# A change to a kernel

A Trainium2 kernel in raw Bass. Each change is traced through the code before it is run; then its result is given, and at the end why.

## The inputs

From the reference program:

~~~python
D_MODEL = 1024
BATCH = 1
SEQ = 256
DEPTH = 2
HALF = D_MODEL // 2
HGRN_HEADS = 4
HGRN_DIM = HALF // HGRN_HEADS
HGRN_CHUNK = 64
FOX_HEADS = 8
FOX_DIM = HALF // FOX_HEADS
LRU_WIDTH = HALF
LRU_BLOCKS = 8
LRU_BLOCK_DIM = LRU_WIDTH // LRU_BLOCKS
LRU_C = 8.0
CONV_WIDTH = 4
SB_HEADS = 8
SB_DIM = HALF // SB_HEADS
Q_BLOCK = 128
D_FF = -(-8 * D_MODEL // (3 * 256)) * 256
N_EVEN = (DEPTH + 1) // 2
N_ODD = DEPTH // 2
ALPHA = (2 * DEPTH) ** 0.25
BETA = (8 * DEPTH) ** -0.25
EVEN_IN = 7 * HALF + FOX_HEADS
ODD_IN = 2 * LRU_WIDTH + 3 * HALF
EPS = 1e-5
N_EVEN_2 = (DEPTH + 1) // 2
N_ODD_2 = DEPTH // 2
EPS_2 = 1e-6
NEG = -1e30
TINY = 1e-30
D_FF_2 = 2816
NUM_BUCKETS = 32
MAX_DISTANCE = 2048
N_BIAS_COLS = 16
MLA_HEADS = 8
MLA_Q_RANK = 256
MLA_KV_RANK = 128
MLA_NOPE = 64
MLA_ROPE = 32
MLA_V = 64
MLA_QK_DIM = MLA_NOPE + MLA_ROPE
ROPE_THETA = 10000.0
DIL_PATTERNS = ((128, 1), (512, 4), (2048, 16))
DIL_HEADS_PER_GROUP = 4
DIL_HEAD_DIM = 64
DIL_BIAS_COL0 = 0
def setup_inputs(seed=0):
    out = dict(first_inputs(seed))
    for name, value in second_inputs(seed + 1).items():
        if name != "x":
            out[name + "_2"] = value
    return out
def setup_inputs(seed=0):
    import zlib
    import numpy as np
    out = dict(_drawn_inputs(seed))
    spreads = {}
    factors = {'ev_fox_bf': 64.0,
     'hgrn_lb': 5.408,
     'ev_hgrn_norm_g': 8.0,
     'od_conv_b': 3.952,
     'od_gate_a_b': 8.0,
     'od_gate_x_b': 8.0,
     'mla_q_a_norm_2': 7.171,
     'mla_kv_a_norm_2': 4.145,
     'mla_q_norm_2': 6.943,
     'mla_k_norm_2': 7.062,
     'dil_q_norm_2': 8.0,
     'dil_k_norm_2': 8.0,
     'swa_q_norm_2': 8.0,
     'swa_k_norm_2': 8.0,
     'swa_sinks_2': 200.0,
     'nsa_q_norm_2': 8.0,
     'nsa_k_norm_2': 8.0,
     'nsa_cmp_pos_2': 3.539,
     'ffn2_norm_2': 3.333}
    for name, (base, spread) in spreads.items():
        noise = np.random.default_rng([zlib.crc32(name.encode()), seed]).standard_normal(out[name].shape)
        drawn = base * np.exp(spread * noise) if base else spread * noise
        out[name] = __import__('jax').numpy.asarray(drawn.astype(out[name].dtype))
    for name, factor in factors.items():
        out[name] = (out[name] * factor).astype(out[name].dtype)
    return out
~~~

## The kernel

This version passes the check below. Parts that the changes do not touch are left out, as marked.

~~~python
from contextlib import ExitStack
from dataclasses import dataclass
import numpy as np
import concourse.bass as bass
from concourse import mybir
F32 = mybir.dt.float32
F32R = mybir.dt.float32r
ALU = mybir.AluOpType
ACT = mybir.ActivationFunctionType
AX = mybir.AxisListType
P = 128
S = 256
TT = S // P
D = 1024
KD = D // P
HALF = D // 2
NH = HALF // P
D_FF = 2816
FT = D_FF // P
ALPHA = 4 ** 0.25
EPS_LN = 1e-5
EPS_RMS = 1e-6
NEG = -1e30
FLT_MAX = 3.0e38
SLOTS = 4
# ... lines 26 to 33 left out
HD = 64
MLA_H, MLA_NOPE, MLA_ROPE = 8, 64, 32
MLA_QK = MLA_NOPE + MLA_ROPE
N_CMP, CMP_STRIDE, CMP_LEN = 15, 16, 32
class Mark:
    def __init__(self, nc, name):
        self.sem = nc.alloc_semaphore(name)
        self.at = 0
    def after(self, n):
        return self.sem, self.at + n
    def passed(self, n):
        self.at += n
# ... lines 46 to 53 left out
class Steps:
    def __init__(self, nc, name):
        self.sem = nc.alloc_semaphore(name)
        self.n = 0
    def done(self, eng, ins):
        self.n += 1
        ins.then_inc(self.sem, 1)
        eng.wait_ge(self.sem, self.n)
# ... lines 62 to 66 left out
class Core:
    def __init__(self, nc, w, out):
        self.nc, self.w, self.out = nc, w, out
        sb = nc.alloc_sbuf_tensor
        self.ident = sb("ident", [P, P], F32)
        self.ones = sb("ones", [P, S], F32)
        self.causal = sb("causal", [P, S], F32)
# ... lines 74 to 77 left out
        self.act_hi, self.act_lo = self.act_both[:, :, 0, :], self.act_both[:, :, 1, :]
# ... lines 79 to 83 left out
        self.spare = sb("gains_and_squares", [P, 3, D], F32)
# ... lines 85 to 90 left out
        self.bias_dram = nc.dram_tensor("bias_rows_dram", (28, 3 * P), F32).ap()
        self.ps = nc.alloc_psum_tensor("banks", [P, 8, BANK], F32)
        self.diag = sb("diag_rrms", [P, TT, P], F32)
        self.eps = sb("eps", [P, 2], F32)
        self.fox_bias = sb("fox_bias", [8, 1], F32)
        self.loaded = Mark(nc, "loaded")
        self.x_loaded = Mark(nc, "x_loaded")
        self.params_loaded = Mark(nc, "params_loaded")
# ... lines 99 to 102 left out
        self.split_ready = Mark(nc, "split_ready")
        self.acc_done = Mark(nc, "acc_done")
        self.rows_ready = Mark(nc, "rows_ready")
        self.consts_ready = Mark(nc, "consts_ready")
# ... lines 107 to 119 left out
        self.product_copied = Mark(nc, "product_copied")
# ... lines 121 to 130 left out
        self.flipped = Mark(nc, "flipped")
        self.flip_copied = Mark(nc, "flip_copied")
# ... lines 133 to 137 left out
        self.act_b = Mark(nc, "act_b")
# ... lines 139 to 148 left out
        self.mix_ready = Mark(nc, "mix_ready")
        self.fox_ready = Mark(nc, "fox_ready")
# ... lines 151 to 157 left out
        self.part_used = nc.alloc_semaphore("part_used")
# ... lines 159 to 163 left out
        self.parts, self.part0, self.next_hi, self.next_lo = [], {}, 0, 0
# ... lines 165 to 167 left out
    def plan_weights(self):
# ... lines 169 to 179 left out
        def columns(name, mat, k, width, order=None):
            self.first[name], self.part0[name] = len(self.items), len(self.parts)
            for b in order or range(-(-width // BANK)):
# ... lines 183 to 187 left out
                src = mat[:, c:c + n].rearrange("(k p) n -> p k n", p=P)
# ... lines 189 to 249 left out
        _, k, w = self.parts[n].raw.shape
        return self.ring_hi[self.parts[n].slot][:, 0:k * w].rearrange("p (k n) -> p k n", k=k)
    def lo(self, n):
        _, k, w = self.parts[n].raw.shape
        return self.ring_lo[self.parts[n].slot][:, 0:k * w].rearrange("p (k n) -> p k n", k=k)
    def split_hi(self, act, until):
        for n in range(self.next_hi, until):
# ... lines 257 to 261 left out
            if part.last_in_slot >= 0:
                act.wait_ge(self.part_used, part.last_in_slot + 1)
            act.activation(self.hi(n), part.raw, ACT.Copy).then_inc(self.part_hi, 1)
        self.next_hi = max(self.next_hi, until)
    def split_lo(self, dve, until):
        for n in range(self.next_lo, until):
            part = self.parts[n]
            dve.wait_ge(self.part_hi, n + 1)
            dve.tensor_tensor(self.lo(n), part.raw, self.hi(n).bitcast(F32), ALU.subtract).then_inc(self.part_split, 1)
# ... lines 271 to 277 left out
    def load_weights(self, sp, until):
        while self.issued < min(until, len(self.items)):
            j = self.issued
            if j >= SLOTS:
                sp.wait_ge(self.weights_used, j - SLOTS + 1)
            for g, (dst, src) in enumerate(self.items[j]):
                sp.dma_start(dst, src).then_inc(self.weights_in[j % SLOTS] if j else self.first_in[g], 16)
            self.issued += 1
# ... lines 286 to 296 left out
GAIN_AT = {name: i for i, name in enumerate(HEAD_GAINS)}
LN_AT = {"ln_g": len(HEAD_GAINS), "ln_b": len(HEAD_GAINS) + 4 * KD}
N_ROWS2 = LN_AT["ln_b"] + 4 * KD
def flat_rows(ap):
    s = ap.shape
    if len(s) == 1:
        return ap.rearrange("(r c) -> r c", c=P)
    if len(s) == 2:
        return ap.rearrange("a (r c) -> (a r) c", c=P)
# ... lines 306 to 359 stand in the diff
    loads.append((k.small[:], w["const_small"]))
    for i, name in enumerate(HEAD_GAINS):
        src = w["nsa_k_norm_2"][0, int(name[-1]):int(name[-1]) + 1, :] if name.startswith("nsa_k") else w[name]
        loads += [(rows2[i:i + 1, half * HD:half * HD + HD], src) for half in range(2)]
    loads.append((k.fox_bias[:], w["ev_fox_bf"].rearrange("a h -> h a")))
    for name, row in LN_AT.items():
        loads.append((rows2[row:row + 4 * KD, :], flat_rows(w[name])))
    rb = w["rel_bias_2"]
    loads += [(table, w["const_bias_tables"]), (rel[0:32, 0:12], rb[:, 0:12]), (rel[0:32, 12:20], rb[:, 0:8]),
              (rel[0:32, 20:28], rb[:, 8:16]), (rel[32:32 + MASK_SETS, :], w["const_bias_sets"])]
    return loads
def parameter_columns(k, pe, rows, rows2, table, rel, bias):
    pe.wait_ge(*k.params_loaded.after(0))
    pe.transpose(k.ps[:, 4, 0:N_ROWS], rows[0:N_ROWS, :], k.ident[0:N_ROWS, 0:N_ROWS])
    pe.transpose(k.ps[:, 5, 0:N_ROWS2], rows2[0:N_ROWS2, :], k.ident[0:N_ROWS2, 0:N_ROWS2])
    pe.matmul(k.ps[0:BIAS_HEADS, 6, 0:3 * P], rel, table, start=True, stop=True).then_inc(k.pe_c.sem, 1)
def copy_parameters(k, dve, bias):
    dve.wait_ge(*k.pe_c.after(1))
    dve.tensor_copy(bias, k.ps[0:BIAS_HEADS, 6, 0:3 * P]).then_inc(k.dve_c.sem, 1)
# ... lines 379 to 381 left out
    for _ in range(n):
        pe.matmul(k.ps[:, bank, 0:S], k.ones[:, 0:P], k.ones[:], start=True, stop=True)
def load_gains(k, block, layer_norm, gains, free=()):
    k.gains = gains
    @block.sync
    def _(sp):
        i, j = layer_norm
        if k.finished.at:
            sp.wait_ge(*k.finished.after(0))
        for mark in free:
            sp.wait_ge(*mark)
        for n, name in enumerate(("ln_g", "ln_b")):
            row = k.w[name][i, j:j + 1, :]
            sp.dma_start(gains[:, n], row.to_broadcast([P, D])).then_inc(k.gains_loaded.sem, 16)
    k.gains_loaded.passed(32)
def norm(k, block, residual, layer_norm=None, rms=None, rows=False):
    ps, x, st = k.ps, k.x, k.st
# ... lines 399 to 406 left out
    banks = (2, 3, 6, 7)
# ... lines 408 to 512 left out
    def _(pe):
        for t in (1, 0):
# ... lines 515 to 520 left out
            for m, q in enumerate((0, 4, 1, 5, 2, 6, 3, 7)):
                c = S * (q // 4) + P * t
                ins = pe.transpose(ps[:, banks[q % 4], c:c + P], x[:, t, P * q:P * q + P], k.ident[:])
                if m % 2 and t == 0:
                    ins.then_inc(k.flipped.sem, 1)
# ... lines 526 to 531 left out
    ready = [k.split_ready.after(q + 1) for q in range(KD)]
# ... lines 533 to 542 left out
        ins = dve.tensor_tensor(k.x[:, t], k.x[:, t], k.gb[:, op], (ALU.mult, ALU.add)[op])
# ... lines 544 to 551 left out
    def _(dve):
        for t in (1, 0):
            acc = k.ps[:, 2 * t:2 * t + 2, :].rearrange("p b n -> p (b n)")
            dve.wait_ge(*k.acc[t])
            dve.scalar_tensor_tensor(out=k.x[:, t], in0=acc, scalar=scale[:, t:t + 1], in1=k.x[:, t],
                                     op0=ALU.mult, op1=ALU.add).then_inc(k.normed_ready.sem, 1)
    @block.sync
    def _(sp):
        for t in (1, 0):
            sp.wait_ge(*k.normed_ready.after(2 - t))
            sp.dma_start(k.out[0, P * t:P * t + P, :], k.x[:, t]).then_inc(k.stored.sem, 16)
        sp.wait_ge(*k.stored.after(16 * TT))
    k.normed_ready.passed(TT)
    k.stored.passed(16 * TT)
def split_products(pe, out, left, right, start, stop, **more):
    pe.matmul(out, left[0], right[0], start=start, stop=False, **more)
# ... lines 568 to 579 stand in the diff
    if late:
        load_gains(k, block, enter["layer_norm"], k.gb)
    done = [0]
    for kind, dst, width in pieces:
# ... lines 584 to 587 left out
    def _(act):
        def copy_results(i):
            kind, dst, width = pieces[i]
            for n in range(done[i + 1] - done[i]):
                if n == 0:
                    act.wait_ge(k.part_used, n0 + per * (i + 1))
# ... lines 594 to 598 left out
                else:
                    rows, tiles = min(P, width), -(-min(S, width) // P)
                    act.activation(dst(n), ps[0:rows, bank(i, n), 0:S * tiles].rearrange("p (m s) -> p m s", m=tiles),
                                   ACT.Copy, scale=factors[i] if factors else 1.0).then_inc(k.product_copied.sem, 1)
        for i in range(len(pieces)):
            for g in range(per):
                k.split_hi(act, n0 + per * i + g + 1)
                if g == per - 1 and i:
                    copy_results(i - 1)
# ... lines 608 to 613 stand in the diff
    @block.vector
    def _(dve):
        for m in range(per * len(pieces)):
            k.split_lo(dve, n0 + m + 1)
            if late and m in finish_at:
                finish_norm(k, dve, finish_at.index(m))
# ... lines 620 to 625 stand in the diff
            if i >= 2:
                pe.wait_ge(*k.product_copied.after(done[i - 1]))
            for g in range(per):
                n = n0 + per * i + g
                wh, wl = k.hi(n), k.lo(n)
                pe.wait_ge(k.part_split, n + 1)
                for e in range(2):
                    q = 2 * g + e
                    start, stop = q == 0, q == kt - 1
                    if i == 0 and ready:
                        pe.wait_ge(*ready[q])
# ... lines 637 to 648 left out
                ins.then_inc(k.part_used, 1)
# ... lines 650 to 652 left out
    def _(sp):
        for dst, src in loads:
            sp.dma_start(dst, src).then_inc(k.params_loaded.sem, 16)
        k.load_weights(sp, first + len(pieces) + SLOTS)
    k.product_copied.passed(done[-1])
    k.finished.passed(late)
class OutProduct:
    def __init__(self, k, name, kt):
        self.k, self.kt = k, kt
        self.first, self.n0 = k.first[name], k.part0[name]
        self.parts = kt
        self.n1 = self.n0 + kt
# ... lines 665 to 689 left out
        def _(sp):
            k.load_weights(sp, self.first + 2 + SLOTS)
# ... lines 692 to 696 left out
    def _(act):
        k.split_hi(act, out.n1 + 2)
    @block.vector
    def _(dve):
        k.split_lo(dve, out.n1 + 2)
    @block.tensor
    def _(pe):
        for m in range(out.parts - 2):
            out.part(pe, m)
        out.last_parts(pe)
    out.weights(block)
def feed_forward(k, block, name, enter, gains=None, ahead=RING, then="sqrt_and_others"):
    ps, nc = k.ps, k.nc
    first, n0 = k.first[name], k.part0[name]
    n1 = n0 + 2 * FT
# ... lines 712 to 715 left out
    ready, half_r = norm(k, block, **enter)
# ... lines 717 to 721 left out
    with ExitStack() as ctx:
        def sb(part, shape, dt):
            return ctx.enter_context(nc.sbuf_tensor(f"{name}_{part}", shape, dt))
# ... lines 725 to 933 left out
def softmax_attention(k, softmaxes, first_tile, base=None, fill=(0, 0, 0)):
    nc, ps = k.nc, k.ps
    M, G = len(softmaxes), len(softmaxes[0]["units"])
# ... lines 937 to 940 left out
    base = base or (lambda p: None)
# ... lines 942 to 945 left out
    with ExitStack() as ctx:
        def sb(name, shape):
            return ctx.enter_context(nc.sbuf_tensor(f"att{k.uid()}_{name}", shape, F32))
        spare = k.spare[:].rearrange("p r n -> p (r n)")
# ... lines 950 to 952 left out
        nmax_u, rows = sb("nmax_u", [P, M, TT, G]), sb("rows", [P, M, TT, G])
        nmax, den, fac, esink = (sb(n, [P, M, TT]) for n in ("nmax", "den", "fac", "esink"))
        block = ctx.enter_context(nc.Block())
# ... lines 956 to 1068 left out
        def _(pool):
            for m in range(M):
                pool.wait_ge(*k.dve_a.after(m + 1))
                if m >= DIAGS:
                    pool.wait_ge(*k.probs_flipped.after(G * (m - DIAGS + 1)))
                pool.tensor_tensor(diag[:, m % DIAGS], bc(k.ident[:], 1, TT), bc(fac[:, m, :], 2, P), ALU.mult)\
                    .then_inc(k.pool_a.sem, 1)
        @block.scalar
        def _(act):
            def exponentials(m):
# ... lines 1079 to 1083 left out
                for u in range(G):
# ... lines 1085 to 1087 left out
                    for t in range(TT):
                        a, b = blocks[t]
                        ins = act.activation(probs[:, n % DEPTH, a:b], logits[:, n % DEPTH, a:b], ACT.Exp,
                                             bias=top[:, t:t + 1], scale=-1.0, accum_out=rows[:, m, t, u:u + 1])
# ... lines 1092 to 1107 left out
class Attention:
    def __init__(self, k, ctx, pairs, first_tile, base=None, banks=(4, 5, 6, 7), started=(), values_in=None):
        self.k, self.pairs, self.first_tile = k, pairs, first_tile
        self.base = base or (lambda tile: None)
        self.banks, self.started, self.values_in = banks, started, values_in
# ... lines 1113 to 1118 left out
        M, G = self.M, self.G
        def sb(name, shape):
            return ctx.enter_context(k.nc.sbuf_tensor(f"att{k.uid()}_{name}", shape, F32))
        self.probs = sb("probs", [P, self.DEPTH, 3 * P])
        self.probs_T = k.spare[:].rearrange("p r n -> p (r n)").rearrange("p (r j n) -> p r j n", r=self.RING_T, j=2)
        self.nmax_u, self.rows = sb("nmax_u", [P, M, 2, TT, G]), sb("rows", [P, M, 2, TT, G])
# ... lines 1125 to 1134 left out
    def mixed(self, tile):
# ... lines 1136 to 1203 left out
    def vector(self, dve, i):
# ... lines 1205 to 1231 left out
        def factors(m):
# ... lines 1233 to 1310 left out
    def passed(self):
        k, duos, M = self.k, self.duos, self.M
        for mark, n in ((k.scores_ready, duos), (k.heads_ready, duos), (k.logits_ready, 2 * duos),
                        (k.probs_flipped, 2 * duos), (k.pool_a, 2 * duos), (k.probs_T_ready, duos), (k.act_a, duos),
                        (k.probs_ready, M), (k.dve_a, M), (k.dve_b, sum(not self.plain(m) for m in range(M)))):
            mark.passed(n)
        tiles = self.pairs[-1]["tile"] + 1
        k.act_b.passed(tiles)
        k.heads_done.passed(tiles)
def attend(k, block, att, out=None, parts_at=None, split_at=None, other_tiles=None):
    def tile_waits(pe, m):
        for tile in (m // 2 * 2, m // 2 * 2 + 1):
            if tile >= att.first_tile and tile - att.first_tile <= att.pairs[-1]["tile"]:
                pe.wait_ge(*k.heads_done.after(tile - att.first_tile + 1))
# ... lines 1325 to 1327 left out
    def _(pool):
        att.scale(pool)
    @block.tensor
    def _(pe):
        for i in range(att.steps):
            att.tensor(pe, i)
            for m in (parts_at or {}).get(i, ()):
                tile_waits(pe, m)
                out.part(pe, m)
        if out:
            tile_waits(pe, out.parts - 1)
            out.last_parts(pe)
    @block.vector
    def _(dve):
        for i in range(att.steps):
            att.vector(dve, i)
            if i in (split_at or {}):
                k.split_lo(dve, out.n0 + split_at[i])
    @block.scalar
    def _(act):
        for i in range(att.steps):
            att.scalar(act, i)
            if i in (split_at or {}):
                k.split_hi(act, out.n0 + split_at[i])
    att.passed()
# ... lines 1353 to 1357 left out
class Hgrn:
    DIFF = {10: 0, 11: 1, 13: 2, 14: 3, 16: 4, 17: 5, 19: 6, 20: 7}
    EXP = {11: 0, 12: 1, 14: 2, 15: 3, 17: 4, 18: 5, 20: 6, 21: 7}
# ... lines 1361 to 1369 stand in the diff
        self.B = k.xn[:, 1, :].rearrange("p (h s) -> p h s", h=H)
        self.X = sb("levels", [P, self.BUFS, H * S])
        self.sT = sb("scores_T", [P, H, 3, P])
        self.lbs, self.lb, self.oml, self.top, self.tot = (
            k.spare[:, 2, c:c + n] for c, n in ((128, 12), (140, 4), (144, 4), (148, 4), (152, 4)))
        self.ng = k.spare[:, 2, 0:P]
        self.o2, self.sil = (k.spare[:, i, :].rearrange("p (t n) -> p t n", t=TT) for i in range(2))
# ... lines 1377 to 1379 left out
        self.mixed = k.xn[:, :, 0:HALF]
    def heads(self, ap):
        return ap.rearrange("p t (h n) -> p (t h) n", h=self.H)
    def half(self, ap, i, second):
# ... lines 1384 to 1389 left out
    def start(self, block):
        k, w = self.k, self.k.w
        @block.sync
        def _(sp):
            sp.dma_start(self.masks, w["const_hgrn_masks"]).then_inc(k.loaded.sem, 16)
            sp.dma_start(self.ng, w["ev_hgrn_norm_g"].to_broadcast([P, P])).then_inc(k.loaded.sem, 16)
            k.load_weights(sp, SLOTS + 1)
            sp.wait_ge(*k.dve_c.after(1))
            sp.dma_start(k.bias_dram, self.params["bias"]).then_inc(k.bias_stored.sem, 16)
# ... lines 1399 to 1414 left out
    def tensor(self, pe, m):
        k, ps, H = self.k, self.k.ps, self.H
# ... lines 1417 to 1441 left out
        if m == 22:
            pe.wait_ge(*k.level_kept.after(len(LEVELS) + 1))
            for t in range(TT):
                for h in range(H):
                    for s in range(t + 1):
# ... lines 1447 to 1452 stand in the diff
            act.wait_ge(*k.dve_a.after(1))
            act.activation(self.lbs, self.lbs, ACT.Exp).then_inc(k.act_a.sem, 1)
            act.wait_ge(*k.product_copied.after(2))
            act.activation(self.key, self.z, ACT.Sigmoid, scale=-1.0).then_inc(k.act_a.sem, 1)
# ... lines 1457 to 1460 left out
        if m in self.EXP:
# ... lines 1462 to 1464 left out
            act.activation(self.half(x, i, 0), self.half(x, i, 0), ACT.Exp, scale=-1.0)
            act.activation(self.half(x, i, 1), self.half(x, i, 1), ACT.Exp).then_inc(k.level_exp.sem, 1)
# ... lines 1467 to 1470 left out
            act.wait_ge(*k.pe_b.after(1))
            act.wait_ge(*k.bias_stored.after(16))
            act.activation(self.o2, self.o, ACT.Square).then_inc(k.act_a.sem, 1)
# ... lines 1474 to 1479 stand in the diff
            copy_parameters(k, dve, self.params["bias"])
            row = k.cols[:, PARAM_AT["hgrn_lb"]:PARAM_AT["hgrn_lb"] + 12]
            k.dve.done(dve, dve.tensor_tensor(self.top, row[:, 0:4], row[:, 4:8], ALU.max))
            k.dve.done(dve, dve.tensor_tensor(self.top, self.top, row[:, 8:12], ALU.max))
            dve.tensor_tensor(self.lbs.rearrange("p (r c) -> p r c", r=3), row.rearrange("p (r c) -> p r c", r=3),
                              bc(self.top, 1, 3), ALU.subtract).then_inc(k.dve_a.sem, 1)
# ... lines 1486 to 1505 left out
        if m in self.DIFF:
# ... lines 1507 to 1511 left out
            dve.tensor_tensor(self.level(i).rearrange("p (r c) -> p r c", c=2 * c), pairs,
                              pairs[:, :, c - 1:c].to_broadcast([P, H * S // (2 * c), 2 * c]),
                              ALU.subtract).then_inc(k.level_diff.sem, 1)
# ... lines 1515 to 1531 left out
        if m == 28:
            dve.wait_ge(*k.act_a.after(6))
# ... lines 1534 to 1566 stand in the diff
                                  k.act_hi[:, n:n + 2].bitcast(F32), ALU.subtract).then_inc(k.split_ready.sem, 1)
    def passed(self):
        k, N = self.k, len(LEVELS)
        for mark, n in ((k.loaded, 32), (k.act_a, 7), (k.dve_a, 4), (k.dve_c, 1), (k.pe_b, 1), (k.pe_c, 1),
                        (k.pool_a, 1), (k.pool_b, 1), (k.level_diff, N), (k.level_exp, N), (k.level_scaled, N),
                        (k.level_made, N + 1), (k.level_kept, N + 1), (k.mix_ready, 1), (k.flipped, 2),
                        (k.flip_copied, 2)):
            mark.passed(n)
        ready = k.split_ready.after(2)
        k.split_ready.passed(2)
        return ready
def log_sigmoid_parts(k, act, dve_mark, act_mark, x, a, n):
    k.act.done(act, act.activation(a, x, ACT.Abs))
    k.act.done(act, act.activation(a, a, ACT.Exp, scale=-1.0))
    return act.activation(a, a, ACT.Ln, bias=1.0)
class Fox:
    H = 8
    def __init__(self, k, ctx, q, key, v, f, c):
        self.k, self.q, self.key, self.v, self.f, self.c = k, q, key, v, f, c
        self.one = ctx.enter_context(k.nc.sbuf_tensor("fox_one_hot", [self.H, self.H, P], F32))
        self.lf = k.r_rows[0:self.H, :]
    def start(self, block):
        k, H = self.k, self.H
        @block.gpsimd
        def _(pool):
            pool.tensor_copy(self.one[:], k.ident[0:H, 0:H].unsqueeze(2).to_broadcast([H, H, P]))\
                .then_inc(k.fox_ready.sem, 1)
# ... lines 1594 to 1600 stand in the diff
            act.preload_act_table_set("natural_log_exp_and_others")
            act.wait_ge(*k.params_loaded.after(0))
# ... lines 1603 to 1617 stand in the diff
                    v=lambda s: self.v[:, s, HD * h:HD * h + HD], bias=self.k.causal,
                    extra=(self.one[:, h, :], self.c))
class Side:
    def __init__(self, *parts):
        self.parts = parts
    def tensor(self, pe, m):
        for x in self.parts:
            x.tensor(pe, m)
    def scalar(self, act, m):
        for x in self.parts:
            x.scalar(act, m)
# ... lines 1629 to 1635 stand in the diff
        fox = Fox(k, ctx, qb, kb, vb, fb, c)
        def feature(dst):
            return "feature", lambda m: dst[:, 2 * m:2 * m + 2, :], HALF
# ... lines 1639 to 1653 stand in the diff
        k.fox_ready.passed(2)
# ... lines 1655 to 1661 stand in the diff
        self.k, self.gr, self.a, self.u, self.r, self.ig = k, gr, a, u, r, ig
        def sb(name, shape):
            return ctx.enter_context(k.nc.sbuf_tensor(f"lru_{name}", shape, F32))
        self.pad = sb("padded", [P, NH, S + 3])
        self.xc, self.th, self.g3 = (sb(n, [P, NH, S]) for n in ("xc", "th", "g3"))
        self.wa, self.wx = sb("wa", [P, NH, HD]), sb("wx", [P, NH, HD])
        self.sp8, self.sl = sb("sp8", [P, NH]), sb("sl", [P, NH])
        self.col = {n: k.cols[:, PARAM_AT[n]:PARAM_AT[n] + 4] for n in
                    ("od_conv_b", "od_gate_a_b", "od_gate_x_b", "od_lru_lambda")}
    def loads(self, block, n0):
        k, w = self.k, self.k.w
        @block.sync
        def _(sp):
            sp.wait_ge(k.part_used, n0 + 1)
            sp.dma_start(self.wa[:], w["od_gate_a_w"][0].rearrange("(t n) i j -> (n i) t j", n=2)).then_inc(k.loaded.sem, 16)
            sp.dma_start(self.wx[:], w["od_gate_x_w"][0].rearrange("(t n) i j -> (n i) t j", n=2)).then_inc(k.loaded.sem, 16)
        @block.gpsimd
        def _(pool):
            pool.wait_ge(k.part_used, n0 + 1)
            pool.memset(self.pad[:, :, 0:3], 0.0).then_inc(k.pool_a.sem, 1)
    def gate(self, n):
        return self.k.ps[:, 4 + n % 4, S * (n // 4):S * (n // 4) + S]
    def tensor(self, pe, m):
# ... lines 1685 to 1690 left out
        for n in range(4) if m == 8 else range(4, 8):
            t, mat = n // 2, (self.wx if n % 2 else self.wa)
            if n >= 4:
                pe.wait_ge(*k.act_b.after(n - 3))
            for b in range(2):
                rows = slice(HD * b, HD * b + HD)
                ins = pe.matmul(self.gate(n)[rows, :], mat[rows, t, :], self.xc[rows, t, :], start=True, stop=True)
            ins.then_inc(k.pe_a.sem, 1)
    def scalar(self, act, m):
# ... lines 1700 to 1703 left out
        if m in (12, 14):
            for n in range(4) if m == 12 else range(4, 8):
                t, which = n // 2, n % 2
                act.wait_ge(*k.pe_a.after(n + 1))
                act.activation((self.ig if which else self.r)[:, t, :], self.gate(n), ACT.Sigmoid,
                               bias=self.col["od_gate_x_b" if which else "od_gate_a_b"][:, t:t + 1])\
# ... lines 1710 to 1775 left out
    def end(self, block, read):
        k, g3 = self.k, self.g3
        @block.scalar
        def _(act):
            act.wait_ge(*read)
            act.wait_ge(*k.dve_b.after(4))
            act.activation(k.act_hi[:, 0:NH, :], g3[:], ACT.Copy).then_inc(k.act_b.sem, 1)
        @block.vector
        def _(dve):
            dve.wait_ge(*k.act_b.after(3 * NH + 4))
            dve.tensor_tensor(k.act_lo[:, 0:NH, :], g3[:], k.act_hi[:, 0:NH, :].bitcast(F32), ALU.subtract)\
               .then_inc(k.dve_b.sem, 1)
# ... lines 1788 to 1793 left out
        ready = k.dve_b.after(5)
        k.dve_b.passed(5)
        return ready
def stick_masks(k, block, minus, shut, tri, n0):
    @block.gpsimd
    def _(pool):
# ... lines 1800 to 1803 left out
        for c in (0, 2 * P):
            for buf, fill in ((minus, 0.0), (shut, NEG)):
                pool.affine_select(out=buf[:, c:c + P], in_=buf[:, c:c + P], compare_op=ALU.is_gt, fill=fill,
                                   base=0, pattern=[[1, P]], channel_multiplier=-1)
        pool.affine_select(out=tri[:], in_=tri[:], compare_op=ALU.is_ge, fill=0.0, base=0,
                           pattern=[[-1, P]], channel_multiplier=1).then_inc(k.pool_b.sem, 1)
def stick_breaking(k, block, dead, q, key, v, minus, shut, tri, out, lru_ready):
    nc, ps = k.nc, k.ps
    H = 8
# ... lines 1813 to 1820 left out
    def mixed(pair):
        return ps[:, 7, S * (pair % 2):S * (pair % 2) + S]
    @block.tensor
    def _(pe):
        def rows(h):
# ... lines 1826 to 1892 left out
    def _(dve):
# ... lines 1894 to 1907 left out
        def finish(pair):
            dve.wait_ge(*k.act_b.after(pair + 1))
            dve.tensor_tensor(k.act_lo[:, NH + pair], mixed(pair),
                              k.act_hi[:, NH + pair].bitcast(F32), ALU.subtract).then_inc(k.heads_done.sem, 1)
# ... lines 1912 to 1926 left out
def odd_layer(k, block, enter):
    with ExitStack() as ctx:
        def sb(name, shape):
            return ctx.enter_context(k.nc.sbuf_tensor(f"od_{name}", shape, F32))
# ... lines 1931 to 1933 left out
        n0 = k.part0["od_in"]
        def feature(dst, at=0):
# ... lines 1936 to 1938 left out
        product(k, block, "od_in", KD, [feature(lru.pad, 3), feature(gr), feature(qd), feature(kd),
                                        ("token", lambda t: vd[:, t, :], HALF)], enter, then=None,
                factors=[1.0, 1.0, HD ** -0.5, 1.0, 1.0], side=lru, finish_at=(13, 15))
        out = OutProduct(k, "od_out", KD)
        ready = lru.end(block, (k.part_used, out.n0))
        stick_breaking(k, block, lru.th[:].rearrange("p a b -> p (a b)"), qd, kd, vd, minus, shut, tri, out, ready)
        out.weights(block)
def new_stage(k):
    stage = ExitStack()
    k.open_ring(stage)
    return stage, stage.enter_context(k.nc.Block())
# ... lines 1950 to 1958 stand in the diff
    return stage, block
DELTA = np.arange(3 * P) - (P - 1)
MASK_SETS = 5
BIAS_HEADS = 12 + 8 + 8
def bias_tables():
# ... lines 1964 to 1968 left out
    causal = DELTA >= 0
# ... lines 1970 to 1976 left out
def small_tables():
# ... lines 1978 to 1981 left out
    end = np.arange(16) * CMP_STRIDE + CMP_LEN - 1
# ... lines 1983 to 1991 left out
def load_bias(k, eng, dst, first, n):
    eng.wait_ge(*k.bias_stored.after(16))
    src = bass.AP(k.bias_dram.tensor, first * 3 * P, [[1, P], [3 * P, n], [1, S]])
    eng.dma_start(dst, src).then_inc(k.bias_loaded.sem, 16)
# ... lines 1996 to 1998 left out
def mla(k, z):
    nc, ps, w = k.nc, k.ps, k.w
    H, QK = MLA_H, MLA_QK
    with ExitStack() as ctx:
        def sb(name, shape):
            return ctx.enter_context(nc.sbuf_tensor(f"mla_{name}", shape, F32))
        qT, kT = sb("qT", [QK, H, S]), sb("kT", [QK, H, S])
        kv = sb("kv", [P, TT, H, P])
        with ExitStack() as inner:
            def sbi(name, shape):
                return inner.enter_context(nc.sbuf_tensor(f"mla_{name}", shape, F32))
# ... lines 2010 to 2020 left out
                def _(sp):
                    sp.dma_start(gains[:, 0], w["mla_q_norm_2"].to_broadcast([P, QK])).then_inc(k.loaded.sem, 16)
                    sp.dma_start(gains[:, 1], w["mla_k_norm_2"].to_broadcast([P, QK])).then_inc(k.loaded.sem, 16)
                @block.scalar
                def _(act):
                    for t in range(TT):
                        for i, (a, b) in enumerate(lat):
                            act.activation(cn[:, t, a:b], z[:, t, a:b], ACT.Square,
                                           scale=(b - a) ** -0.5, accum_out=ss[:, 2 * t + i:2 * t + i + 1])\
                               .then_inc(k.act_a.sem, 1)
                    act.wait_ge(*k.dve_a.after(1))
                    act.activation(ss[:], ss[:], ACT.Sqrt).then_inc(k.act_a.sem, 1)
# ... lines 2033 to 2049 left out
                def _(pe):
                    keep_warm(k, pe, 10, 7)
                    pe.wait_ge(*k.dve_a.after(2))
                    for m in range(3):
                        for t in range(TT):
                            ins = pe.transpose(ps[:, m, P * t:P * t + P], cn[:, t, P * m:P * m + P], k.ident[:])
                        ins.then_inc(k.pe_a.sem, 1)
# ... lines 2057 to 2078 left out
                def _(dve):
                    for t in range(TT):
                        if t == 0:
                            dve.wait_ge(*k.pe_a.after(1))
                        else:
                            dve.wait_ge(k.weights_used, j + 1)
                        q = qk[:, 0, t].rearrange("p h d -> p (h d)")
                        dve.tensor_copy(q[:, 0:BANK], ps[:, 4 * t, :])
                        dve.tensor_copy(q[:, BANK:768], ps[:, 4 * t + 1, 0:256])
                @block.scalar
                def _(act):
                    for t in range(TT):
                        if t == 0:
                            act.wait_ge(*k.pe_a.after(1))
                        else:
                            act.wait_ge(k.weights_used, j + 1)
                        act.activation(kv[:, t], ps[:, 4 * t + 2:4 * t + 4, :].rearrange("p b (h d) -> p (b h) d", d=P),
                                       ACT.Copy)
                @block.gpsimd
                def _(pool):
                    for t in range(TT):
                        pool.tensor_copy(qk[:, 1, t, :, MLA_NOPE:QK], bc(z[:, t, 384:416], 1, H))
                @block.sync
                def _(sp):
                    k.load_weights(sp, j + 1 + SLOTS)
# ... lines 2104 to 2115 left out
            with nc.Block() as block:
                @block.gpsimd
                def _(pool):
                    k.pool.done(pool, pool.tensor_copy(qk[:, 1, :, :, 0:MLA_NOPE], kv[:, :, :, 0:MLA_NOPE]))
                    pool.sem_inc(k.pool_a.sem, 1)
                    pool.wait_ge(*k.dve_a.after(2))
                    rotary(k, pool, k.pool, 1)
                    pool.sem_inc(k.pool_a.sem, 1)
                @block.scalar
                def _(act):
# ... lines 2126 to 2130 left out
                    for n in range(2 * H // 2):
                        which, m = n // (H // 2), n % (H // 2)
                        act.wait_ge(*k.pe_a.after(n + 1))
                        dst = (kT if which else qT)[:, 2 * m:2 * m + 2, :]
# ... lines 2135 to 2177 left out
def norm_and_flip(k, name, src, n_blocks, q_blocks, dst, tiles, gates=None):
    nc, ps = k.nc, k.ps
    B = n_blocks
    with ExitStack() as ctx:
        def sb(part, shape):
            return ctx.enter_context(nc.sbuf_tensor(f"{name}_{part}", shape, F32))
# ... lines 2184 to 2294 left out
            def _(dve):
                dve.wait_ge(*k.bias_loaded.after(16))
# ... lines 2297 to 2306 left out
    z, bias = k.layer_views((TT, 2720), (12, S))
    @block.sync
    def _(sp):
        sp.wait_ge(*k.acc[0])
        load_bias(k, sp, bias[:], 0, 12)
# ... lines 2312 to 2319 left out
def compressed(k, z, zT, q_tile, gate, vblk, prT):
    nc, ps, w = k.nc, k.ps, k.w
    G, H, C, GC = 2, 8, N_CMP, 2 * N_CMP
    small = k.small
    j = k.first["cmp_w1"]
    with ExitStack() as ctx:
        def sb(name, shape):
            return ctx.enter_context(nc.sbuf_tensor(f"cmp_{name}", shape, F32))
# ... lines 2328 to 2337 left out
            def _(sp):
                sp.dma_start(w2[:], w["nsa_cmp_w2_2"][0].rearrange("a p d -> p a d")).then_inc(k.loaded.sem, 16)
                k.load_weights(sp, j + 1 + SLOTS)
# ... lines 2341 to 2462 left out
def sparse_layer(k, stage, block, enter):
    nc, w = k.nc, k.w
    assert S // 64 <= 16
    with ExitStack() as ctx:
        def sb(name, shape):
            return ctx.enter_context(nc.sbuf_tensor(f"cd_{name}", shape, F32))
        z, bias = k.layer_views([TT, 2072], [16, S])
# ... lines 2470 to 2475 left out
        def _(sp):
            sp.wait_ge(*k.acc[0])
            load_bias(k, sp, bias[:], 12, 16)
            sp.dma_start(sink[:, 0, :], w["swa_sinks_2"].to_broadcast([P, 8])).then_inc(k.bias_loaded.sem, 16)
# ... lines 2480 to 2483 left out
            def _(dve):
                dve.wait_ge(*k.bias_loaded.after(32))
                dve.tensor_scalar(sink[:, 1, :], sink[:, 0, :], -1.0, None, ALU.mult)
# ... lines 2487 to 2505 left out
        H = 8
# ... lines 2507 to 2543 left out
    stage, block = first_block(k)
# ... lines 2545 to 2560 left out
~~~

## The check

Each version is built for the chip and then run in the instruction-level simulator with its race detector on. The run must end, and the outputs must be finite and agree with the reference within bounds. A version can fail by a data race, a semaphore race, a deadlock, NaN or inf, wrong values, a read of memory that it has not written, or a refusal by the build. The simulator fills memory that was never written with NaN and refuses most reads of bytes that still belong to an earlier tile.

## Change 1, to the kernel above

~~~diff
--- before.py
+++ after.py
@@ -306,54 +306,59 @@
     if len(s) == 3:
         return ap.rearrange("a b (r c) -> (a b r) c", c=P)
     return ap.rearrange("a b (r l) c -> (a b r) (l c)", l=2)
-def begin(k, loads):
-    nc, w, ps = k.nc, k.w, k.ps
-    with nc.Block() as block:
-        @block.sync
-        def _(sp):
+def begin(k, block, loads):
+    w, ps = k.w, k.ps
+    @block.sync
+    def _(sp):
+        for t in range(TT):
+            sp.dma_start(k.x[:, t], w["x"][0, P * t:P * t + P, :]).then_inc(k.x_loaded.sem, 16)
+        half = len(loads) // 2
+        for j, group in enumerate((loads[:half], loads[half:])):
+            k.load_weights(sp, j + 1)
+            for dst, src in group:
+                sp.dma_start(dst, src).then_inc(k.params_loaded.sem, 16)
+        k.load_weights(sp, 3)
+    @block.scalar
+    def _(act):
+        for q in range(0, KD, 2):
+            act.wait_ge(*k.flipped.after(q // 2 + 1))
+            act.activation(k.act_hi[:, q:q + 2], ps[:, 4 + q // 2, :], ACT.Copy).then_inc(k.flip_copied.sem, 1)
+    @block.gpsimd
+    def _(pool):
+        k.pool.done(pool, pool.memset(k.ident[:], 0.0))
+        pool.affine_select(out=k.ident[:], in_=k.ident[:], compare_op=ALU.not_equal, fill=1.0, base=0,
+                           pattern=[[-1, P]], channel_multiplier=1).then_inc(k.consts_ready.sem, 1)
+        pool.memset(k.ones[:], 1.0)
+        k.pool.done(pool, pool.memset(k.causal[:], 0.0))
+        pool.affine_select(out=k.causal[:], in_=k.causal[:], compare_op=ALU.is_ge, fill=NEG, base=P,
+                           pattern=[[-1, S]], channel_multiplier=1).then_inc(k.consts_ready.sem, 1)
+    @block.tensor
+    def _(pe):
+        pe.wait_ge(*k.consts_ready.after(1))
+        pe.wait_ge(*k.x_loaded.after(16 * TT))
+        for q in range(KD):
             for t in range(TT):
-                sp.dma_start(k.x[:, t], w["x"][0, P * t:P * t + P, :]).then_inc(k.x_loaded.sem, 16)
-            k.load_weights(sp, 2)
-            for dst, src in loads:
-                sp.dma_start(dst, src).then_inc(k.params_loaded.sem, 16)
-            k.load_weights(sp, SLOTS)
-        @block.scalar
-        def _(act):
-            for q in range(0, KD, 2):
-                act.wait_ge(*k.flipped.after(q // 2 + 1))
-                act.activation(k.act_hi[:, q:q + 2], ps[:, 4 + q // 2, :], ACT.Copy).then_inc(k.flip_copied.sem, 1)
-        @block.gpsimd
-        def _(pool):
-            k.pool.done(pool, pool.memset(k.ident[:], 0.0))
-            pool.affine_select(out=k.ident[:], in_=k.ident[:], compare_op=ALU.not_equal, fill=1.0, base=0,
-                               pattern=[[-1, P]], channel_multiplier=1).then_inc(k.consts_ready.sem, 1)
-            pool.memset(k.ones[:], 1.0)
-            k.pool.done(pool, pool.memset(k.causal[:], 0.0))
-            pool.affine_select(out=k.causal[:], in_=k.causal[:], compare_op=ALU.is_ge, fill=NEG, base=P,
-                               pattern=[[-1, S]], channel_multiplier=1)
-        @block.tensor
-        def _(pe):
-            pe.wait_ge(*k.consts_ready.after(1))
-            pe.wait_ge(*k.x_loaded.after(16 * TT))
-            for q in range(KD):
-                for t in range(TT):
-                    c = S * (q % 2) + P * t
-                    ins = pe.transpose(ps[:, 4 + q // 2, c:c + P], k.x[:, t, P * q:P * q + P], k.ident[:])
-                if q % 2:
-                    ins.then_inc(k.flipped.sem, 1)
-        @block.vector
-        def _(dve):
-            dve.memset(k.eps[:, 0:1], EPS_LN)
-            dve.memset(k.eps[:, 1:2], EPS_RMS)
-            for q in range(0, KD, 2):
-                dve.wait_ge(*k.flip_copied.after(q // 2 + 1))
-                dve.tensor_tensor(k.act_lo[:, q:q + 2], ps[:, 4 + q // 2, :].rearrange("p (q s) -> p q s", q=2),
-                                  k.act_hi[:, q:q + 2].bitcast(F32), ALU.subtract)
+                c = S * (q % 2) + P * t
+                ins = pe.transpose(ps[:, 4 + q // 2, c:c + P], k.x[:, t, P * q:P * q + P], k.ident[:])
+            if q % 2:
+                ins.then_inc(k.flipped.sem, 1)
+    @block.vector
+    def _(dve):
+        dve.memset(k.eps[:, 0:1], EPS_LN)
+        dve.memset(k.eps[:, 1:2], EPS_RMS)
+        for q in range(0, KD, 2):
+            dve.wait_ge(*k.flip_copied.after(q // 2 + 1))
+            dve.tensor_tensor(k.act_lo[:, q:q + 2], ps[:, 4 + q // 2, :].rearrange("p (q s) -> p q s", q=2),
+                              k.act_hi[:, q:q + 2].bitcast(F32), ALU.subtract).then_inc(k.split_ready.sem, 1)
+        dve.wait_ge(*k.consts_ready.after(2))
     k.x_loaded.passed(16 * TT)
     k.params_loaded.passed(16 * len(loads))
-    k.consts_ready.passed(1)
+    k.consts_ready.passed(2)
     k.flipped.passed(KD // 2)
     k.flip_copied.passed(KD // 2)
+    ready = [k.split_ready.after(q // 2 + 1) for q in range(KD)]
+    k.split_ready.passed(KD // 2)
+    return ready
 def param_loads(k, rows, rows2, table, rel):
     w = k.w
     loads = [(rows[PARAM_AT[name]:PARAM_AT[name] + n, :], flat_rows(w[name])) for name, n in PARAM_ROWS]
@@ -568,12 +573,11 @@
     pe.matmul(out, left[0], right[1], start=False, stop=False, **more)
     return pe.matmul(out, left[1], right[0], start=False, stop=stop, **more)
 def product(k, block, name, kt, pieces, enter=None, ahead=2, then="sqrt_and_others", loads=(), scaled=False,
-            factors=None, side=None, finish_at=(11, 13)):
+            factors=None, side=None, finish_at=(11, 13), ready=None):
     ps = k.ps
     first, n0 = k.first[name], k.part0[name]
     per = kt // 2
     n1 = n0 + per * len(pieces)
-    ready = None
     if enter:
         ready, _ = norm(k, block, **enter)
     late = bool(enter) and k.unfinished
@@ -608,6 +612,8 @@
                 if side:
                     side.scalar(act, per * i + g)
         k.split_hi(act, n1 + ahead)
+        if side:
+            side.scalar(act, n1 - n0)
         copy_results(len(pieces) - 1)
         if then:
             act.preload_act_table_set(then)
@@ -620,6 +626,8 @@
             if side:
                 side.vector(dve, m)
         k.split_lo(dve, n1 + min(ahead, 2))
+        if side:
+            side.vector(dve, n1 - n0)
     @block.tensor
     def _(pe):
         for i, (kind, dst, width) in enumerate(pieces):
@@ -1361,9 +1369,10 @@
     ROUND = {9: 0, 10: 1, 11: 2, 13: 3, 14: 4, 16: 5, 17: 6, 19: 7, 20: 8}
     KEEP = {13: 0, 14: 1, 15: 2, 17: 3, 18: 4, 20: 5, 21: 6, 23: 7, 24: 8}
     BUFS = 3
-    def __init__(self, k, ctx, q, z, v, g, key, params):
+    def __init__(self, k, ctx, q, z, v, g, key, params, read):
         self.k, self.q, self.z, self.v, self.g, self.key, self.params = k, q, z, v, g, key, params
         H = self.H = HGRN_HEADS
+        self.read = read
         def sb(name, shape):
             return ctx.enter_context(k.nc.sbuf_tensor(f"hgrn_{name}", shape, F32))
         self.masks = k.xn[:, 0, :].rearrange("p (l n) -> p l n", n=P)
@@ -1447,6 +1456,14 @@
                         ins = pe.matmul(self.o[:, t, P * h:P * h + P], self.sT[:, h, t + s, :],
                                         self.v[:, s, P * h:P * h + P], start=s == 0, stop=s == t)
             ins.then_inc(k.pe_b.sem, 1)
+        if m == 30:
+            pe.wait_ge(*k.mix_ready.after(1))
+            for n in range(NH):
+                for t in range(TT):
+                    c = S * (n % 2) + P * t
+                    ins = pe.transpose(ps[:, 4 + n // 2, c:c + P], self.mixed[:, t, P * n:P * n + P], k.ident[:])
+                if n % 2:
+                    ins.then_inc(k.flipped.sem, 1)
     def scalar(self, act, m):
         k = self.k
         if m == 8:
@@ -1474,6 +1491,12 @@
         if m == 30:
             act.wait_ge(*k.dve_a.after(4))
             act.activation(self.rms[:], self.ssq[:], ACT.Sqrt).then_inc(k.act_a.sem, 1)
+        if m == 32:
+            act.wait_ge(*self.read)
+            for n in (0, 2):
+                act.wait_ge(*k.flipped.after(n // 2 + 1))
+                act.activation(k.act_hi[:, n:n + 2], k.ps[:, 4 + n // 2, :].rearrange("p (q s) -> p q s", q=2),
+                               ACT.Copy).then_inc(k.flip_copied.sem, 1)
     def vector(self, dve, m):
         k, H, ps = self.k, self.H, self.k.ps
         if m == 7:
@@ -1534,33 +1557,13 @@
             k.dve.done(dve, dve.tensor_reduce(self.ssq[:], self.heads(self.o2), AX.X, ALU.add))
             dve.tensor_scalar(self.ssq[:], self.ssq[:], 1.0 / HGRN_DIM, EPS_LN, ALU.mult, ALU.add)\
                .then_inc(k.dve_a.sem, 1)
-    def end(self, block, read):
-        k, ps = self.k, self.k.ps
-        @block.vector
-        def _(dve):
+        if m == 31:
             dve.wait_ge(*k.act_a.after(7))
             k.dve.done(dve, dve.reciprocal(self.rms[:], self.rms[:]))
             k.dve.done(dve, dve.tensor_tensor(self.heads(self.o2), self.heads(self.o), bc(self.rms[:], 2, P), ALU.mult))
             dve.wait_ge(*k.pool_a.after(1))
             dve.tensor_tensor(self.mixed, self.o2, self.sil, ALU.mult).then_inc(k.mix_ready.sem, 1)
-        @block.tensor
-        def _(pe):
-            pe.wait_ge(*k.mix_ready.after(1))
-            for n in range(NH):
-                for t in range(TT):
-                    c = S * (n % 2) + P * t
-                    ins = pe.transpose(ps[:, 4 + n // 2, c:c + P], self.mixed[:, t, P * n:P * n + P], k.ident[:])
-                if n % 2:
-                    ins.then_inc(k.flipped.sem, 1)
-        @block.scalar
-        def _(act):
-            act.wait_ge(*read)
-            for n in (0, 2):
-                act.wait_ge(*k.flipped.after(n // 2 + 1))
-                act.activation(k.act_hi[:, n:n + 2], ps[:, 4 + n // 2, :].rearrange("p (q s) -> p q s", q=2),
-                               ACT.Copy).then_inc(k.flip_copied.sem, 1)
-        @block.vector
-        def _(dve):
+        if m == 32:
             for n in (0, 2):
                 dve.wait_ge(*k.flip_copied.after(n // 2 + 1))
                 dve.tensor_tensor(k.act_lo[:, n:n + 2], ps[:, 4 + n // 2, :].rearrange("p (q s) -> p q s", q=2),
@@ -1594,7 +1597,13 @@
     def tensor(self, pe, m):
         pass
     def vector(self, dve, m):
-        pass
+        k, f = self.k, self.f
+        if m == 32:
+            dve.wait_ge(*k.act_b.after(1))
+            k.dve.done(dve, dve.scalar_tensor_tensor(out=f, in0=f, scalar=0.0, in1=self.lf, op0=ALU.min,
+                                                     op1=ALU.subtract))
+            k.dve.done(dve, dve.tensor_scalar(f, f, -1.0, None, ALU.mult))
+            dve.tensor_tensor_scan(self.c, k.ones[0:self.H, :], f, 0.0, ALU.mult, ALU.add).then_inc(k.fox_ready.sem, 1)
     def scalar(self, act, m):
         k = self.k
         if m == 31:
@@ -1603,15 +1612,6 @@
             act.wait_ge(*k.product_copied.after(13))
             k.act.done(act, act.activation(self.f, self.f, ACT.Identity, bias=k.fox_bias[:]))
             log_sigmoid_parts(k, act, None, None, self.f, self.lf, 1).then_inc(k.act_b.sem, 1)
-    def end(self, block):
-        k, f = self.k, self.f
-        @block.vector
-        def _(dve):
-            dve.wait_ge(*k.act_b.after(1))
-            k.dve.done(dve, dve.scalar_tensor_tensor(out=f, in0=f, scalar=0.0, in1=self.lf, op0=ALU.min,
-                                                     op1=ALU.subtract))
-            k.dve.done(dve, dve.tensor_scalar(f, f, -1.0, None, ALU.mult))
-            dve.tensor_tensor_scan(self.c, k.ones[0:self.H, :], f, 0.0, ALU.mult, ALU.add).then_inc(k.fox_ready.sem, 1)
     def unit(self, h):
         r = slice(HD * (h % 2), HD * (h % 2) + HD)
         return dict(q=lambda t: self.q[r, h // 2, P * t:P * t + P], kT=self.key[r, h // 2, :],
@@ -1629,7 +1629,7 @@
     def vector(self, dve, m):
         for x in self.parts:
             x.vector(dve, m)
-def even_layer(k, block, params):
+def even_layer(k, block, ready, params):
     with ExitStack() as ctx:
         qa, fa, qb, kb, key, ia, ga, vb = k.layer_views(*[(NH, S)] * 5, *[(TT, HALF)] * 3)
         fb, c = k.diag[0:8, :, :].rearrange("p t n -> p (t n)"), k.layer[0:8, 8 * D:8 * D + S]
@@ -1639,15 +1639,13 @@
         def token(dst):
             return "token", lambda t: dst[:, t, :], HALF
         with ExitStack() as early:
-            hgrn = Hgrn(k, early, qa, fa, ia, ga, key, params)
+            hgrn = Hgrn(k, early, qa, fa, ia, ga, key, params, (k.part_used, k.part0["ev_out"]))
             fox.start(block)
             hgrn.start(block)
             product(k, block, "ev_in", KD, [feature(fa), feature(qa), token(ia), token(ga), feature(qb), feature(kb),
                                             ("feature", lambda m: fb.unsqueeze(1), 8), token(vb)],
-                    side=Side(hgrn, fox), factors=[1.0] * 4 + [HD ** -0.5] + [1.0] * 3, then=None)
+                    side=Side(fox, hgrn), factors=[1.0] * 4 + [HD ** -0.5] + [1.0] * 3, then=None, ready=ready)
             out = OutProduct(k, "ev_out", KD)
-            fox.end(block)
-            hgrn.end(block, (k.part_used, out.n0))
             hgrn_ready = hgrn.passed()
         k.act_b.passed(1)
         fox_ready = k.fox_ready.after(2)
@@ -1655,7 +1653,7 @@
         att = Attention(k, ctx, [dict(tile=p, first=True, last=True, units=[(fox.unit(2 * p), fox.unit(2 * p + 1))])
                                  for p in range(fox.H // 2)], NH, banks=(6, 7, 4, 5), started=(fox_ready, k.product_copied.after(-3)),
                         values_in=k.product_copied.after(0))
-        attend(k, block, att, out, {0: [0], 1: [1], 3: [2], 4: [3], 6: [4], 7: [5]}, {0: 4, 3: 6, 5: 8}, hgrn_ready)
+        attend(k, block, att, out, {0: [0], 1: [1], 3: [2], 4: [3], 6: [4], 7: [5]}, {0: 3, 1: 4, 3: 5, 4: 6, 5: 7, 6: 8, 7: 10}, hgrn_ready)
         out.weights(block)
 class Lru:
     def __init__(self, k, ctx, gr, a, u, r, ig):
@@ -1950,9 +1948,9 @@
 def first_block(k):
     rows, rows2 = k.xn[:, 1, 0:P], k.xn[:, 1, P:2 * P]
     table, rel = k.xn[0:32 + MASK_SETS, 1, 2 * P:5 * P], k.xn[0:32 + MASK_SETS, 1, 5 * P:5 * P + BIAS_HEADS]
-    begin(k, param_loads(k, rows, rows2, table, rel))
     stage, block = new_stage(k)
-    even_layer(k, block, dict(rows=rows, rows2=rows2, table=table, rel=rel, bias=k.spare[0:BIAS_HEADS, 0, 0:3 * P]))
+    ready = begin(k, block, param_loads(k, rows, rows2, table, rel))
+    even_layer(k, block, ready, dict(rows=rows, rows2=rows2, table=table, rel=rel, bias=k.spare[0:BIAS_HEADS, 0, 0:3 * P]))
     feed_forward(k, block, "ffn0", dict(residual=(ALPHA, 1.0), layer_norm=(0, 0)))
     odd_layer(k, block, dict(residual=(ALPHA, 1.0), layer_norm=(0, 1)))
     feed_forward(k, block, "ffn1", dict(residual=(ALPHA, 1.0), layer_norm=(1, 0)), gains=(1, 1))
~~~

### Trace

1. Hunks in order.
   - `begin`: its own `nc.Block` is gone. It uses `x_loaded`, `params_loaded`, `consts_ready` (now 2), `flipped`, `flip_copied`, `split_ready` (4 new increments), banks 4 to 7, and weight items 0, 1, 2.
   - `product`: takes `ready`. It calls `side.scalar` and `side.vector` once more with `n1 - n0`, before `copy_results(len(pieces) - 1)` on the scalar queue.
   - `Hgrn`: takes `read`. Transposes move to tensor m=30, flip copies to scalar m=32, normalisation to vector m=31, splits to vector m=32.
   - `Fox`: `end` moves to vector m=32.
   - `even_layer`: `Side(fox, hgrn)`, `ready`, and no `end` calls. `split_at` has new steps and a last value of 10.
   - `first_block`: the stage opens before `begin`.

2. Without the block barrier, are the constants ordered? Pool writes `ident` (consts 1), `ones`, and `causal` (consts 2). The vector queue ends its `begin` part with `dve.wait_ge(*k.consts_ready.after(2))`. Every `part_split` increment comes later on that queue, and PE starts part 0 with `pe.wait_ge(k.part_split, n + 1)`. `fox.start` reads `ident[0:H, 0:H]` on Pool. The affine_select that wrote it is followed by `k.pool.done(pool, pool.memset(k.causal[:], 0.0))`, a completion wait on a later Pool instruction. This closes.

3. Are the activations ready for product part 0? The vector queue increments `split_ready` after each of its four subtractions. `ready[q]` is `after(q // 2 + 1)`, so q=0,1 wait for 1 and q=6,7 wait for 4. Each subtraction waited on `flip_copied`, so `act_hi` is covered too. The argument default is None and `if enter:` overrides it. This closes.

4. Can `parameter_columns` overwrite banks 4 to 6 while `begin` still reads them? It waits only on `params_loaded`. Its call is left out. `copy_parameters` runs at vector m=7. If the call is in `Hgrn.tensor`, it follows the `part_split` wait of step 2 and so follows all of `begin`'s vector reads. The printed lines show no fault.

5. DMA order: `begin` issues item 0, half of the parameters, item 1, the rest, item 2. `hgrn.start` issues the masks and gains, then `load_weights(sp, SLOTS + 1)`, which is items 3 and 4. Item 4 waits for `weights_used` 1, which the vector queue gives after item 0. The bias store waits for `dve_c`, which is produced at m=7 by parts of items 0 and 1. There is no cycle. The masks go to `xn[:, 0]` and the parameter rows to `xn[:, 1]`, which are disjoint.

6. Does the interleaving deadlock? There are 8 pieces and `per` is 4, so m runs 0 to 31 and the extra call is m=32.
   - PE m=30 waits for `mix_ready`, which comes from vector m=31. That needs `part_hi` for part 31 and `act_a` 7 from scalar m=30.
   - Scalar m=30 needs `dve_a` 4 from vector m=28, which is earlier. Scalar m=31 runs `copy_results(6)`, which waits for `part_used` n0+28, already given.
   - The copy counts are six pieces of 2, then 1 for `fb`, so `product_copied.after(13)` is met there.
   - PE is released, does part 31, and gives `part_used` n0+32. That is `read` for scalar m=32.
   - Piece 7 on PE waits for `done[6]`, the copies of pieces 0 to 5. This does not need the last copy.
   No cycle is visible.

7. Vector m=32: fox waits for `act_b` 1 (scalar m=31), scans with `ones`, and gives `fox_ready`. Hgrn then waits for `flip_copied` 1 and 2 and gives `split_ready`. `split_lo(n1 + 2)` before it needs `split_hi(act, n1 + ahead)`, which precedes scalar m=32. `flipped.at` is 4 throughout the product and `hgrn.passed()` comes after. The counts agree.

8. The scalar queue's order has changed. Before, it ran `copy_results(7)` (two copies of `vb` from PSUM) and then the flip copies in `hgrn.end`. Now it runs the flip copies at m=32, then `copy_results(len(pieces) - 1)`. Did anything rely on the old order?
   - `hgrn_ready` is `split_ready`, reached through `flip_copied`. Before, `split_ready` implied that the `vb` copies, earlier on the FIFO scalar queue, had finished. Now it implies only that the flips were copied.
   - `attend` receives `hgrn_ready` as `other_tiles`. Its use is left out, presumably in the tile waits.
   - The first output part is at step 0: `{0: [0], 1: [1], ...}`. Its printed tile wait tests `tile >= att.first_tile` with tiles 0, 1 against NH=4, so no `heads_done` wait is issued.

9. Which banks meet? The accumulators are `k.ps[:, 2 * t:2 * t + 2, :]`, banks 0 to 3. Tile waits pair parts (0,1), (2,3), so a part covers two row tiles and one 512-column half. Parts 0 and 1 together start all four banks. Product pieces alternate between two buffers, as `i >= 2` waits for `done[i - 1]`. The side work holds 4 to 7, which leaves 0 to 3 for the product. So `vb`, piece 7, lies in two of banks 0 to 3, and parts 0 and 1 overwrite those.

10. What orders the scalar read of `vb` before those PE writes? `started` holds `fox_ready` and `k.product_copied.after(-3)`, which is 12 of 15 and covers neither `vb` copy. `values_in=k.product_copied.after(0)` does cover them, but it belongs to the use of the values, which needs probabilities and so comes after step 0's scores. `part_split` for output parts 0 and 1 comes from `split_hi(act, n1 + ahead)`, issued before the `vb` copies. `fox_ready` depends on scalar m=31, also earlier. Every printed wait before `out.part(pe, 0)` is therefore satisfied without the two copies. After the second `flip_copied`, ACT does two bank-sized copies while the vector engine does one split and PE is released. The Trainium skill (PSUM — Partial Sum Buffer) says that a TensorE write and a ScalarE read in one bank and quadrant at once is a collision that the chip does not arbitrate. The bodies of `OutProduct.part` and `Attention.tensor` are left out, so a further wait there would close it. No printed line does.

11. Remaining places. Banks 4 and 5 under the flips: the first attention banks are 6, 7, and on the vector queue fox's work comes before hgrn's splits, as before. `mixed` overwrites masks and `B` only after the `act_a` 7 chain through `pe_b` and `level_kept`. `split_at` 0:3 and 1:4 serve part 2 at step 3 and part 3 at step 4. The value 10 at step 7 splits two feed-forward parts whose slots were last used by earlier output parts. The ring size is left out, but with four or more slots part 9 needs at most part 5, issued at step 7. No fault is shown.

12. Weighing: constants, activation readiness, the m=30 to m=32 interleaving and the counts all close. The one ordering the change removes is that of the last `vb` copies before `split_ready`, and the output product's first writes to banks 0 to 3 appear to have rested on it. The forecast is an unordered PSUM read and write at the start of the attention. It is uncertain because the output part's own waits are left out.

Verdict before the run: it fails with a data race (chance of passing: 42 in 100).

### Result

The version failed with a data race.

~~~text
PsumBankConflict: PSUM bank conflict (core 0): PE WRITE(banks) and the earlier Activation READ(banks) both use PSUM bank 2, partitions 0-31, and nothing orders them: the earlier instruction is Activation instruction #81 and engine PE is only synchronized with Activation instructions through #80.
Prior Instruction I-350 : ACT Activation wait:S[part_used]>=32 out=[dt.float32@layer_set+7168:[[8512, 128], [1, 512]]] in=[dt.float32@banks_set+1024:[[4096, 128], [1, 512]], 0, 1, 0] func=ActivationFunctionType.Copy  update:S[product_copied]++1
Current Instruction I-1320 :  PE Matmult out=[dt.float32@banks_set+1024:[[4096, 128], [1, 512]]] in=[dt.float32r@ring_hi0_set:[[1024, 128], [1, 512]], dt.float32r@act_both_set+128:[[4096, 128], [1, 128]]] start_tensor_calc=True stop_tensor_calc=False tile_size=(128, 128) tile_position=(0, 0) 
~~~

## Trying a fix

Step 10 found it. Activation #81, waiting for `part_used` 32, is the first `vb` copy, out of bank 2; PE is synchronized through #80, and I-1320 starts `t` = 1 of output part 0 there. `side.scalar(act, n1 - n0)` must follow `copy_results(len(pieces) - 1)`, so `split_ready` again implies both copies.

~~~diff
--- before.py
+++ after.py
@@ -613,7 +613,7 @@
                     side.scalar(act, per * i + g)
         k.split_hi(act, n1 + ahead)
+        copy_results(len(pieces) - 1)
         if side:
             side.scalar(act, n1 - n0)
-        copy_results(len(pieces) - 1)
         if then:
             act.preload_act_table_set(then)
~~~

Both `vb` copies now precede the flip copies on the scalar queue, so `flip_copied` and then `split_ready` cover banks 2 and 3, as before the change. The copies need only `part_used` n0+32, which `read` needs too, so no cycle and no count changes. The remaining risk is a fault hidden so far: the extra side call in the odd layer, or `split_at` 7: 10 against left-out ring sizes. That risk looks small. Chance of passing: 82 in 100.

The patched version passed the check.

The run confirms that the patched version passes the check; it was not run on a chip. The patch cures the fault and gives up only the flip copies' place ahead of the `vb` copies. A PE wait in `attend` on `k.product_copied.after(0)` before `out.part` could mend it too. That I-1320 belongs to output part 0, that this part waits on `split_ready`, and that the second `vb` copy reads bank 3, rest on left-out lines.

## Why change 1 failed

The rule comes from the message and from the Trainium skill's PSUM page: a TensorE write and a ScalarE read of one bank and quadrant must be ordered. Before the change `hgrn.end` issued the flip copies after `product` had issued the `vb` copies, so ACT's FIFO queue put both `vb` copies before the flip copies, and so before `split_ready`. On a chip an overlap raises an error and corrupts the read, and an early matmul could replace `vb`, so a chip is exposed too (not run).

The trace in hindsight. The forecast was right. Steps 8 to 10 decided it, and they hold: the swapped ACT order, `vb` in banks that the output product writes, and no printed wait covering its copies. The recounts hold: 12 copies for six pieces, 13 with `fb`, 15 with `vb`.

Step 8 guessed how `other_tiles` is used, and step 9 inferred the product's banks. Step 10 left open a wait inside `OutProduct.part` or `Attention.tensor`. The message settles that none covers the first `vb` copy, and that this copy reads bank 2. Step 4 rested on the unseen call of `parameter_columns`, and step 11 on the unseen ring size. The patched version keeps both pieces of code, and its run raised nothing there.

To carry over. When work with its own completion signal is moved ahead of PSUM evacuations on one engine's queue, list the later writers of those banks and check that each is still ordered after the evacuations, by a wait on the evacuations themselves or on a later compute instruction or drain on that queue, directly or through other engines, or by a block barrier.
